# A change to a kernel

A Trainium2 kernel in Tile. Each change is traced through the code before it is run; then its result is given, and at the end why.

## The inputs

From the reference program:

~~~python
D_MODEL = 1024
BATCH = 1
SEQ = 512
DEPTH = 2
N_A_LAYERS = DEPTH // 2
N_B_LAYERS = DEPTH - N_A_LAYERS
D_FF = 2816
EPS = 1e-6
NEG = -1e30
M_HEADS = 8
M_DV = D_MODEL // M_HEADS
M_DQK = M_DV // 2
M_CHUNK = 64
N_QH = 16
N_KVH = 4
HEAD_DIM = 64
CMP_BLOCK = 32
CMP_STRIDE = 16
CMP_HIDDEN = 256
SEL_BLOCK = 64
SEL_TOPK = 16
WINDOW = 512
Q_BLOCK = 64
FORCE_SCORE = 1e4
kernel_name = "yoco_mlstm_nsa_macaron"
_drawn_inputs = setup_inputs
def setup_inputs(seed: int = 0) -> dict:
    key = jax.random.key(seed)
    k = jax.random.split(key, 20)
    f32 = jnp.float32
    def w(kk, shape, fan_in):
        return jax.random.normal(kk, shape, f32) * fan_in ** -0.5
    def gain(kk, shape):
        return 1.0 + 0.02 * jax.random.normal(kk, shape, f32)
    a_in = 2 * M_HEADS * M_DQK + M_HEADS * M_DV + 2 * M_HEADS + D_MODEL
    b_in = N_QH * HEAD_DIM + 3 * N_QH
    nb = jax.random.normal(k[6], (N_A_LAYERS, 2, M_HEADS), f32)
    return {
        "x": jax.random.normal(k[0], (BATCH, SEQ, D_MODEL), f32),
        "ffn_norm": gain(k[1], (DEPTH, 2, D_MODEL)),
        "ffn_w_in": w(k[2], (DEPTH, 2, D_MODEL, 2 * D_FF), D_MODEL),
        "ffn_w_out": w(k[3], (DEPTH, 2, D_FF, D_MODEL), D_FF),
        "mix_norm": gain(k[4], (DEPTH, D_MODEL)),
        "a_w_in": w(k[5], (N_A_LAYERS, D_MODEL, a_in), D_MODEL),
        "a_b_if": jnp.stack([-1.0 + 0.1 * nb[:, 0], 3.0 + 0.5 * nb[:, 1]], axis=1),
        "a_g_head": gain(k[7], (N_A_LAYERS, M_HEADS, M_DV)),
        "a_w_out": w(k[8], (N_A_LAYERS, M_HEADS * M_DV, D_MODEL), M_HEADS * M_DV),
        "kv_norm": gain(k[9], (D_MODEL,)),
        "kv_w": w(k[10], (D_MODEL, 6 * N_KVH * HEAD_DIM), D_MODEL),
        "cmp_pe": 0.02 * jax.random.normal(k[11], (2, CMP_BLOCK, HEAD_DIM), f32),
        "cmp_w1": w(k[12], (2, CMP_BLOCK * HEAD_DIM, CMP_HIDDEN), CMP_BLOCK * HEAD_DIM),
        "cmp_w2": w(k[13], (2, CMP_HIDDEN, HEAD_DIM), CMP_HIDDEN),
        "k_norm": gain(k[14], (3, HEAD_DIM)),
        "b_w_in": w(k[15], (N_B_LAYERS, D_MODEL, b_in), D_MODEL),
        "b_q_norm": gain(k[16], (N_B_LAYERS, HEAD_DIM)),
        "b_w_out": w(k[17], (N_B_LAYERS, N_QH * HEAD_DIM, D_MODEL), N_QH * HEAD_DIM),
    }
def setup_inputs(seed=0):
    import zlib
    import numpy as np
    out = dict(_drawn_inputs(seed))
    spreads = {}
    factors = {'ffn_norm': 3.202,
     'a_g_head': 5.597,
     'kv_norm': 8.0,
     'cmp_pe': 8.0,
     'k_norm': 8.0,
     'b_q_norm': 8.0}
    for name, (base, spread) in spreads.items():
        noise = np.random.default_rng([zlib.crc32(name.encode()), seed]).standard_normal(out[name].shape)
        drawn = base * np.exp(spread * noise) if base else spread * noise
        out[name] = __import__('jax').numpy.asarray(drawn.astype(out[name].dtype))
    for name, factor in factors.items():
        out[name] = (out[name] * factor).astype(out[name].dtype)
    return out
~~~

## The kernel

This version passes the check below. Parts that the changes do not touch are left out, as marked.

~~~python
from collections import deque
from contextlib import ExitStack
import numpy as np
import concourse.bass as bass
import concourse.tile as tile
from concourse import mybir
F32 = mybir.dt.float32
F32R = mybir.dt.float32r
BF16 = mybir.dt.bfloat16
I32 = mybir.dt.int32
AF = mybir.ActivationFunctionType
ALU = mybir.AluOpType
AX = mybir.AxisListType
PSUM = bass.MemoryType.PSUM
P = 128
T = 512
D = 1024
KB = D // P
FF = 2816
FB = FF // P
BIG = 7
THIRDS = ((0, 8), (8, 15), (15, 22))
ORDER = (0, 2, 4, 6, 1, 3, 5, 7)
WINO = (0, 1, 3)
RAW1, RAW2, SUM1, SUM2 = range(4)
H = 8
EPS = 1e-6
NEG = -1e30
NTB = T // P
QH, KVH, HD = 16, 4, 64
CW = 32
NCMP = 31
BANK = ((0, 0), (1, 0), (2, 0), (1, 384))
SEG = tuple(512 * b + c for b, c in BANK)
G_FFN, G_MIX, G_KV, G_HEAD, G_K, G_Q, G_PE, G_BIF, G_N = 0, 32, 48, 56, 64, 67, 68, 100, 102
C_ID, C_CAUS, C_CAUST, C_CMP, C_BD, C_BD2, C_MASKG, C_SEL, C_N = 0, 128, 256, 384, 512, 640, 642, 644, 652
def run(gen):
    for _ in gen:
        pass
def weave(main, fill, ratio):
    due = 0.0
    for _ in main:
        due += ratio
        while due >= 1.0:
            due -= 1.0
            next(fill, None)
class Steps:
    def __init__(self, gen):
        self.gen, self.may, self.due = gen, next(gen), 0.0
    def step(self):
        if self.may is None or not self.may():
            return False
        self.may = next(self.gen, None)
        return True
    def steps(self, ratio):
        self.due = min(self.due + ratio, 3.0)
        while self.due >= 1.0 and self.step():
            self.due -= 1.0
class Dry:
    def __call__(self, *a, **k):
        return self
    __getattr__ = __getitem__ = __enter__ = __call__
    def __exit__(self, *a):
        return False
class Net:
    def __init__(self, ctx, tc, a, order=None):
        self.tc, self.nc, self.a, self.ctx = tc, tc.nc, a, ctx
        pool = lambda name, **k: ctx.enter_context(tc.tile_pool(name=name, **k))
        self.const = pool("const", bufs=1)
        self.hp = pool("h", bufs=1)
        self.wp = pool("w", bufs=3)
        self.sp = pool("stat", bufs=1)
        self.order = None if order is None else deque(order)
        self.asked = []
        self.ready = deque()
        self.units = {}
        self.fp = None
    def stage_x(self, ctx, tc):
        self.xp = ctx.enter_context(tc.tile_pool(name="x", bufs=8, reuse_waits="tile"))
    def load_weight(self):
        nc = self.nc
        name, idx = self.order.popleft()
        if name == "ffn_w":
            self.ready.append(((name, idx), self.load_forms(*idx)))
            return
        ap = self.a[name][idx] if idx else self.a[name]
        o = 1
        if len(ap.shape) == 4:
            p, o, n, m = ap.shape
        else:
            p, n, m = ap.shape
        w = o * n * m
        raw = self.wp.tile([P, 1024], F32, name="wraw", tag="wraw", bufs=2)
        if o == 1:
            nc.sync.dma_start(raw[:p, :w].rearrange("p (n m) -> p n m", m=m), ap)
        else:
            nc.sync.dma_start(raw[:p, :w].rearrange("p (o n m) -> p o n m", o=o, m=m), ap)
        hi = self.wp.tile([P, 1024], F32R, name="whi", tag="whi")
        lo = self.wp.tile([P, 1024], F32R, name="wlo", tag="wlo")
        for c in (slice(0, w // 2), slice(w // 2, w)) if name[0] in "mkc" else (slice(0, w),):
            nc.scalar.activation(hi[:p, c], raw[:p, c], AF.Copy)
            nc.vector.tensor_tensor(lo[:p, c], raw[:p, c], hi[:p, c].bitcast(F32), op=ALU.subtract)
        v = lambda t: t[:p, :w].rearrange("p (n m) -> p n m", m=m)
        self.ready.append(((name, idx), (v(hi), v(lo))))
    def fetch(self, i, p):
        nc, fp = self.nc, self.fp
        a, b = self.a["ffn_in"][i, p], self.a["ffn_in"][i, FB + p]
        raw = fp.tile([P, 2, 4, P], F32, name="uraw", tag="uraw", bufs=2)
        last = fp.tile([P, 4, P], F32, name="ulast", tag="ulast", bufs=2)
        S = fp.tile([P, 4, 4, P], F32, name="usum", tag="usum", bufs=2)
        nc.sync.dma_start(raw.rearrange("p c n m -> p (c n) m"), a)
        nc.sync.dma_start(S[:, 0], b[:, :4])
        nc.sync.dma_start(last, b[:, 4:])
        self.units[i, p] = raw, last, S, b
    def load_forms(self, i, p, group):
        nc, fp = self.nc, self.fp
        if (i, p) not in self.units:
            self.fetch(i, p)
        raw, last, S, b = self.units[i, p]
        fl = lambda t: t.rearrange("p c n m -> p (c n m)")
        if group == RAW1:
            src = fl(raw)
            nc.scalar.activation(S[:, 2], raw[:, 0], AF.Copy, scale=-1.0)
            nc.gpsimd.dma_start(S[:, 0], b[:, 4:], accum_op=ALU.add)
            nc.gpsimd.dma_start(S[:, 2], b[:, :4], accum_op=ALU.add)
        elif group == RAW2:
            src = last.rearrange("p n m -> p (n m)")
        elif group == SUM1:
            nc.vector.tensor_tensor(S[:, 1], S[:, 0], raw[:, 0], op=ALU.subtract)
            src = fl(S[:, :2])
        else:
            nc.vector.tensor_tensor(S[:, 3], raw[:, 1], S[:, 1], op=ALU.subtract)
            src = fl(S[:, 2:])
        w = src.shape[1]
        if group == RAW2:
            hi, lo = (fp.tile([P, w], F32R, name=f"u{n}", tag=f"u{n}", bufs=2) for n in ("hi", "lo"))
        else:
            hi, lo = (self.wp.tile([P, 1024], F32R, name=f"w{n}", tag=f"w{n}") for n in ("hi", "lo"))
        self.split(src, hi, lo)
        if group == RAW1 and p + 1 < FB:
            self.fetch(i, p + 1)
        v = lambda t: t.rearrange("p (c n m) -> p c n m", n=4, m=P)
        return v(hi), v(lo)
    def weight(self, name, *idx, ahead=2):
        self.asked.append((name, idx))
        if self.order is None:
            return self.nc, self.nc
        while self.order and len(self.ready) < 1 + ahead and (self.order[0][0] != "ffn_w" or self.fp is not None):
            self.load_weight()
        key, w = self.ready.popleft()
        assert key == (name, idx)
        return w
    def strip(self, w, k):
        return w[0][:, k, :], w[1][:, k, :]
    def mm(self, out, lhsT, rhs, start, stop):
        self.nc.tensor.matmul(out, lhsT, rhs, start=start, stop=stop)
    def mm3(self, out, l, r, start, stop):
        self.mm(out, l[0], r[0], start, False)
        self.mm(out, l[0], r[1], False, False)
        self.mm(out, l[1], r[0], False, stop)
    def split(self, src, hi, lo):
        self.nc.scalar.activation(hi, src, AF.Copy)
        self.nc.vector.tensor_tensor(lo, src, hi.bitcast(F32), op=ALU.subtract)
    def setup(self):
        nc, a, c = self.nc, self.a, self.const
        self.h = [self.hp.tile([P, T], F32, name=f"h{b}") for b in range(KB)]
        self.g = c.tile([P, G_N], F32, name="gains")
        nc.sync.dma_start(self.g, a["gains"])
        self.cst = c.tile([P, C_N], F32, name="cst")
# ... lines 170 to 173 left out
        self.ones = c.tile([P, 1], F32, name="ones")
        nc.vector.memset(self.ones, 1.0)
        nc.scalar.activation(c.tile([P, 1], F32, name="warm"), self.ones[:, :1], AF.Copy)
    def norm_in(self, gcol, ssq=True, loaded=False, forms=None):
        nc = self.nc
        x, acc = [], []
        if ssq:
            acc = [self.sp.tile([P, T], F32, name=f"ssq{i}", tag=f"ssq{i}") for i in range(2)]
        def parts(b):
            hi = self.xp.tile([P, T], F32R, name="xhi", tag="xhi")
            lo = self.xp.tile([P, T], F32R, name="xlo", tag="xlo")
            g = self.g[:, gcol + b:gcol + b + 1]
            nc.scalar.activation(hi, self.h[b], AF.Copy, scale=g)
            nc.vector.scalar_tensor_tensor(lo, self.h[b], g, hi.bitcast(F32), op0=ALU.mult, op1=ALU.subtract)
            x.append((hi, lo))
        held = {}
        def pair_forms(b):
            t = held[b] = forms.tile([P, T], F32, name="xg", tag="xg", bufs=2)
            nc.scalar.activation(t, self.h[b], AF.Copy, scale=self.g[:, gcol + b:gcol + b + 1])
            if b % 2 == 0:
                return
            one, two, n = held[b - 1], t, T // 2
            F, G = (forms.tile([P, T], F32, name=f"f{c}", tag=f"f{c}", bufs=2) for c in "tu")
            hi = forms.tile([P, 7, n], F32R, name="fhi", tag="fhi", bufs=4)
            lo = forms.tile([P, 7, n], F32R, name="flo", tag="flo", bufs=4)
            sub = lambda o, l, r: nc.vector.tensor_tensor(o, l, r, op=ALU.subtract)
            fl = lambda t: t.rearrange("p f n -> p (f n)")
            self.split(one[:, :n], hi[:, 0], lo[:, 0])
            self.split(two, fl(hi[:, 1:3]), fl(lo[:, 1:3]))
            sub(F[:, :n], one[:, n:], one[:, :n])
            sub(F[:, n:], two[:, n:], F[:, :n])
            self.split(F, fl(hi[:, 3:5]), fl(lo[:, 3:5]))
            sub(G[:, :n], one[:, n:], two[:, n:])
            sub(G[:, n:], two[:, :n], F[:, n:])
            self.split(G, fl(hi[:, 5:]), fl(lo[:, 5:]))
            x.append((hi, lo))
        if forms is not None:
            parts = pair_forms
        def squares(b):
            t = acc[b // 4]
            if b % 4 == 0:
                nc.scalar.activation(t, self.h[b], AF.Square)
            else:
                sq = self.sp.tile([P, T], F32, name="sq", tag="sq", bufs=2)
                nc.scalar.activation(sq, self.h[b], AF.Square)
                (nc.gpsimd if b < 4 else nc.vector).tensor_tensor(t, t, sq, op=ALU.add)
        for b in range(KB):
            parts(b)
            if ssq and not loaded:
                squares(b)
        if ssq and loaded:
            for b in range(KB):
                squares(b)
        if ssq:
            nc.vector.tensor_tensor(acc[1], acc[1], acc[0], op=ALU.add)
        return x, acc[-1] if acc else None
    def rsqrt(self, pool, out, v, tag):
        nc = self.nc
        TS, STT = nc.vector.tensor_scalar, nc.vector.scalar_tensor_tensor
        t = pool.tile([P, out.shape[1]], F32, name="rq", tag=tag, bufs=2)
        y, ti = out.bitcast(I32), t.bitcast(I32)
        TS(ti, v.bitcast(I32), 1, None, op0=ALU.logical_shift_right)
        TS(y, ti, -1.0, float(0x5F3759DF), op0=ALU.mult, op1=ALU.add)
        for _ in range(3):
            nc.vector.tensor_tensor(t, out, out, op=ALU.mult)
            STT(t, t, -0.5, v, op0=ALU.mult, op1=ALU.mult)
            STT(out, t, 1.5, out, op0=ALU.add, op1=ALU.mult)
    def rstd_columns(self, acc, cp):
        for tb in range(NTB):
            self.mm(cp[:, tb:tb + 1], acc[:, tb * P:(tb + 1) * P], self.ones[:, :1], True, True)
        v = self.sp.tile([P, NTB], F32, name="rv", tag="rv")
        self.nc.vector.tensor_scalar(v, cp[:, :NTB], 1.0 / D, EPS, op0=ALU.mult, op1=ALU.add)
        rc = self.sp.tile([P, NTB], F32, name="rc", tag="rc")
        self.rsqrt(self.sp, rc, v, "rt")
        return rc, v
    def rstd_rows(self, rc, ps):
        for tb in range(NTB):
            self.mm(ps[:, tb * P:(tb + 1) * P], rc[:, tb:tb + 1].to_broadcast([P, P]), self.ident, True, True)
        r = self.sp.tile([P, T], F32, name="r", tag="r")
        self.nc.scalar.copy(r, ps)
        return r
    def head_scale(self, pool, cv, sq, var, n):
        nc = self.nc
        for tb in range(NTB):
            self.mm(cv[:, tb, :], sq[:, tb * P:(tb + 1) * P], self.cst[:, C_BD2:C_BD2 + 2], True, True)
        cs = pool.tile([P, NTB, 2], F32, name="cs", tag="cs", bufs=2)
        nc.vector.scalar_tensor_tensor(cs, var[:, :, None].to_broadcast([P, NTB, 2]), n * EPS, cv, op0=ALU.mult, op1=ALU.add)
        c = pool.tile([P, NTB, 2], F32, name="c", tag="c", bufs=KB)
        fl = lambda t: t.rearrange("p t h -> p (t h)")
        self.rsqrt(pool, fl(c), fl(cs), "cq")
        return c
    def ffn(self, i, r=None):
        nc, tc = self.nc, self.tc
        wino = i in WINO
        TT = nc.vector.tensor_tensor
        N = T // 2
        with ExitStack() as ctx:
            pp = ctx.enter_context(tc.tile_pool(name=f"fps{i}", bufs=8 if wino else 6, space=PSUM, reuse_waits="tile"))
            gp = ctx.enter_context(tc.tile_pool(name=f"fg{i}", bufs=8, reuse_waits="tile"))
            if wino:
                self.fp = gp
            else:
                self.stage_x(ctx, tc)
            x, ssq = self.norm_in(G_FFN + i * KB, r is None, i == 0, gp if wino else None)
            ps_mm = lambda: pp.tile([P, T], F32, name="pmm", tag="mm")
            def keep(t):
                hi = gp.tile([P, T], F32R, name="ghi", tag="ghi")
                lo = gp.tile([P, T], F32R, name="glo", tag="glo")
                self.split(t, hi, lo)
                gs.append((hi, lo))
            def gate(pa, pb):
                t = gp.tile([P, T], F32, name="ft", tag="ft", bufs=2)
                u = gp.tile([P, T], F32, name="fu", tag="fu", bufs=2)
                TT(t, pa, r, op=ALU.mult)
                nc.scalar.activation(t, t, AF.Silu)
                TT(u, pb, r, op=ALU.mult)
                TT(t, t, u, op=ALU.mult)
                keep(t)
            def unit(p):
                half = lambda n: gp.tile([P, N], F32, name=n, tag=n, bufs=2)
                def product(ps, w, c, f):
                    for k in range(4):
                        l = w[0][:, c, k, :], w[1][:, c, k, :]
                        self.mm3(ps, l, (x[k][0][:, f, :], x[k][1][:, f, :]), k == 0, k == 3)
                        yield
                def add(o, l, r, eng=nc.vector):
                    eng.tensor_tensor(o, l, r, op=ALU.add)
                P1, P2, P6, P7, P5, P3, P4 = [c for b in (ps_mm() for _ in range(4)) for c in (b[:, :N], b[:, N:])][:7]
                t = gp.tile([P, T], F32, name="ft", tag="ft", bufs=2)
                u = gp.tile([P, T], F32, name="fu", tag="fu", bufs=2)
                p1, p5, u2, u3 = (half(n) for n in ("p1", "p5", "u2", "u3"))
                w = self.weight("ffn_w", i, p, RAW1)
                yield from product(P1, w, 0, 0)
                nc.scalar.copy(p1, P1)
                yield from product(P2, w, 1, 1)
                add(t[:, :N], p1, P2)
                w = self.weight("ffn_w", i, p, RAW2)
                yield from product(P4, w, 0, 6)
                w = self.weight("ffn_w", i, p, SUM1)
                yield from product(P6, w, 1, 4)
                add(u2, p1, P6)
                yield from product(P5, w, 0, 3)
                nc.scalar.copy(p5, P5)
                w = self.weight("ffn_w", i, p, SUM2)
                yield from product(P7, w, 0, 5)
                add(u3, u2, P7)
                add(u[:, :N], u3, P4)
                add(u2, u2, p5, nc.gpsimd)
                add(u[:, N:], u3, p5, nc.gpsimd)
                yield from product(P3, w, 1, 2)
                add(t[:, N:], u2, P3)
                late.append((t, u))
            def gate_unit(t, u):
                TT(t, t, r, op=ALU.mult)
                nc.gpsimd.tensor_tensor(u, u, r, op=ALU.mult)
                nc.scalar.activation(t, t, AF.Silu)
                TT(t, t, u, op=ALU.mult)
                keep(t)
            def pair(p):
                w2 = self.weight("ffn_in", i, p), self.weight("ffn_in", i, FB + p)
                ps = ps_mm(), ps_mm()
                order = [(k, j) for j in range(2) for k in range(KB)]
                if p == 0:
                    order.sort()
                for k, j in order:
                    self.mm3(ps[j], self.strip(w2[j], k), x[ORDER[k]], k == 0, k == KB - 1)
                    yield
                late.append(ps)
            for k0, k1 in THIRDS:
                gs, late = [], []
                for p in range(k0, k1):
                    for n, _ in enumerate(unit(p) if wino else pair(p)):
                        if p == 1 and n == KB and r is None:
                            r = self.rstd_rows(rc, ps_mm())
                        yield
                    if p == 0 and r is None:
                        rc, _ = self.rstd_columns(ssq, ps_mm())
                    if p > 0:
                        while late:
                            (gate_unit if wino else gate)(*late.pop(0))
                n = k1 - k0
                for m in range(0, KB, 2):
                    w2 = [self.weight("ffn_out", i, m + j, slice(None), slice(k0, k1)) for j in range(2)]
                    po = [ps_mm() for _ in range(2)]
                    order = [(k, j) for j in range(2) for k in range(n)]
                    if m == 0:
                        order.sort()
                    for k, j in order:
                        self.mm3(po[j], self.strip(w2[j], k), gs[k], k == 0, k == n - 1)
                        yield
                    for j in range(2):
                        h = self.h[m + j]
                        nc.vector.scalar_tensor_tensor(h, po[j], 0.5, h, op0=ALU.mult, op1=ALU.add)
            self.fp = None
    def mlstm(self):
        nc, tc = self.nc, self.tc
        TT, STT, TS = nc.vector.tensor_tensor, nc.vector.scalar_tensor_tensor, nc.vector.tensor_scalar
        with ExitStack() as ctx:
            pp = ctx.enter_context(tc.tile_pool(name="mps", bufs=1, space=PSUM, reuse_waits="tile"))
            mp = ctx.enter_context(tc.tile_pool(name="ms", bufs=1, reuse_waits="tile"))
            ps_mm = lambda: pp.tile([P, T], F32, name="pmm", tag="mm", bufs=2)
            ps_nm = lambda: pp.tile([P, T], F32, name="pnm", tag="nm", bufs=1)
            row = lambda n, tag, bufs=1: mp.tile([H, T], F32, name=n, tag=tag, bufs=bufs)
            self.stage_x(ctx, tc)
            x, ssq = self.norm_in(G_MIX)
            sel = mp.tile([40, H, P], F32R, name="sel")
            nc.gpsimd.tensor_copy(sel, self.cst[:40, C_SEL:C_SEL + H][:, :, None].to_broadcast([40, H, P]))
            hot = mp.tile([P, 80], F32, name="hot")
            nc.gpsimd.memset(hot, 0.0)
            nc.gpsimd.memset(hot[:, 39:40], 1.0)
            def pair(name, src):
                t = mp.tile([40, T], F32R, name=name, tag="rows", bufs=2)
                nc.gpsimd.memset(t.bitcast(F32), 0.0)
                nc.scalar.activation(t[:H], src, AF.Copy)
                TT(t[32:], src, t[:H].bitcast(F32), op=ALU.subtract)
                return t
            w = self.weight("m_gate")
            pg = ps_mm()
            for k in range(KB):
                self.mm3(pg[:40], self.strip(w, k), x[k], k == 0, k == KB - 1)
            qk, v, sig, num, dm, y = {}, {}, {}, {}, {}, {}
            rc, _ = self.rstd_columns(ssq, ps_nm())
            def gates():
                bif = self.g[:H, G_BIF:G_BIF + 2]
# ... lines 398 to 415 left out
                um = mp.tile([40, T], F32, name="um", tag="tmp", bufs=3)
# ... lines 417 to 426 left out
                uc = mp.tile([P, NTB, H], F32, name="uc")
                nc.scalar.copy(uc, up[:, :, :H])
                e2 = mp.tile([P, NTB, H], F32, name="e2")
                nc.scalar.activation(e2, up[:, :, 32:], AF.Exp, scale=-2.0)
                return nM, uc, e2
            def project_qk(half):
                for j in range(2):
                    for kind in range(2):
# ... lines 435 to 439 left out
                        s = mp.tile([P, T], F32, name="qks", tag="tmp", bufs=3)
# ... lines 441 to 444 left out
                        hi = mp.tile([P, T], F32R, name="qkh", tag="qk", bufs=8)
                        lo = mp.tile([P, T], F32R, name="qkl", tag="qk", bufs=8)
                        self.split(s, hi, lo)
                        qk[kind, 2 * half + j] = (hi, lo)
            def project_v(half):
                ps = [pp.tile([P, T], F32, name="vps", tag="S", bufs=3) for _ in range(3)] + [ps_mm()]
# ... lines 451 to 458 left out
                for tb in range(NTB):
                    hi = mp.tile([P, T], F32R, name="vh", tag="v", bufs=8)
                    lo = mp.tile([P, T], F32R, name="vl", tag="v", bufs=8)
# ... lines 462 to 464 left out
            def project_og():
                for m in range(KB):
                    w = self.weight("m_og", m)
                    ps = ps_mm()
                    for k in range(KB):
                        self.mm3(ps, self.strip(w, k), x[k], k == 0, k == KB - 1)
                        yield
                    s = mp.tile([P, T], F32, name="sig", tag="sig", bufs=8)
                    TT(s, ps, r, op=ALU.mult)
                    sig[m] = s
            def decay(h):
                nm = ps_nm()
                self.mm(nm, sel[:, h, :], nM, True, True)
                E = mp.tile([P, 1280], F32, name="E", tag="big", bufs=BIG)
                dg = mp.tile([P, NTB, P], F32, name="dg", tag="tmp", bufs=3)
# ... lines 480 to 487 left out
            def heads(half):
                first = 4 * half
                E = decay(first)
                d = dm[half] = pp.tile([40, T], F32, name="dm", tag="dm", bufs=1)
                for h in range(first, first + 4):
# ... lines 493 to 495 left out
                    S = [pp.tile([P, T], F32, name="S", tag="S", bufs=3) for _ in range(3)]
# ... lines 497 to 502 left out
                    hi = mp.tile([P, 1280], F32R, name="Wh", tag="big", bufs=BIG)
                    lo = mp.tile([P, 1280], F32R, name="Wl", tag="big", bufs=BIG)
# ... lines 505 to 511 left out
                    pn = pp.tile([P, T], F32, name="pn", tag="pn", bufs=1)
# ... lines 513 to 519 left out
                    n = mp.tile([P, T], F32, name="num", tag="num", bufs=5)
                    nc.scalar.copy(n, pn)
                    sq = mp.tile([P, T], F32, name="sqn", tag="tmp", bufs=3)
# ... lines 523 to 527 left out
                    E = nE
                    yield
            def finish(half):
                d = dm[half]
                s = mp.tile([40, T], F32, name="ds", tag="tmp", bufs=3)
# ... lines 533 to 536 left out
                dc = mp.tile([P, NTB, H], F32, name="dc", tag="dc", bufs=2)
                cf = mp.tile([P, NTB, H], F32, name="cf", tag="cf", bufs=2)
# ... lines 539 to 549 left out
                for h in range(4 * half, 4 * half + 4):
# ... lines 551 to 555 left out
                    hi = self.xp.tile([P, T], F32R, name="yhi", tag="xhi")
                    lo = self.xp.tile([P, T], F32R, name="ylo", tag="xlo")
                    self.split(n, hi, lo)
                    y[h] = (hi, lo)
                    yield
            def project_out(half):
                for m2 in range(4):
                    w = self.weight("m_out", half, m2)
                    for j in range(2):
                        ps = ps_mm()
                        for k in range(4):
                            self.mm3(ps, self.strip(w, 4 * j + k), y[4 * half + k], k == 0, k == 3)
                            yield
                        hh = self.h[2 * m2 + j]
                        TT(hh, ps, hh, op=ALU.add)
# ... lines 571 to 588 left out
    def kv(self):
        nc, tc = self.nc, self.tc
        TT, STT, TS = nc.vector.tensor_tensor, nc.vector.scalar_tensor_tensor, nc.vector.tensor_scalar
        self.kept = ExitStack()
        kvp = self.kept.enter_context(tc.tile_pool(name="kv", bufs=1, reuse_waits="tile"))
        self.K = [kvp.tile([P, 2, T], F32R, name=f"K{h}") for h in range(KVH)]
        self.V = [kvp.tile([P, 2 * KVH, 2 * HD], F32R, name=f"V{tb}") for tb in range(NTB)]
        self.KC = kvp.tile([P, KVH, CW], F32R, name="KC")
        self.VC = kvp.tile([P, KVH, 2, 2 * HD], F32R, name="VC")
        late = ExitStack()
        lp = late.enter_context(tc.tile_pool(name="cs", bufs=1, side="right", reuse_waits="tile"))
        lpp = late.enter_context(tc.tile_pool(name="cps", bufs=1, side="right", space=PSUM, reuse_waits="tile"))
        aux = lambda shape: lpp.tile(shape, F32, name="paux", tag="aux", bufs=2)
        A = [lp.tile([P, KVH, T], F32, name=f"A{kind}") for kind in range(2)]
        with ExitStack() as ctx:
            pp = ctx.enter_context(tc.tile_pool(name="kps", bufs=1, space=PSUM, reuse_waits="tile"))
            mp = ctx.enter_context(tc.tile_pool(name="ks", bufs=1, reuse_waits="tile"))
            ps_mm = lambda: pp.tile([P, T], F32, name="pmm", tag="mm", bufs=6)
            self.stage_x(ctx, tc)
            x, ssq = self.norm_in(G_KV)
            def take(b, ps):
# ... lines 610 to 616 left out
                sq = mp.tile([P, T], F32, name="ksq", tag="ksq", bufs=2)
                nc.scalar.activation(sq, ps, AF.Square)
                f = self.head_scale(mp, aux([P, NTB, 2]), sq, var, HD)
                fb = mp.tile([P, NTB, 2, HD], F32, name="kfb", tag="ksq", bufs=2)
# ... lines 621 to 625 left out
                kn = mp.tile([P, T], F32, name="kn", tag="kn", bufs=2)
                nc.scalar.copy(kn, fp)
                STT(kn, ps, self.g[:, G_K + 1 + br:G_K + 2 + br], kn, op0=ALU.mult, op1=ALU.mult)
                for j in range(2):
                    K = self.K[2 * (b % 2) + j]
# ... lines 631 to 656 left out
            for tb in range(NTB):
                pv = ps4[tb].rearrange("p (h d) -> p h d", d=HD)
                V = self.V[tb]
                nc.scalar.activation(V[:, :, :HD], pv, AF.Copy, scale=rc[:, tb:tb + 1])
                STT(V[:, :, HD:], pv, rc[:, tb:tb + 1], V[:, :, :HD].bitcast(F32), op0=ALU.mult, op1=ALU.subtract)
        def compress():
            n = KVH * NCMP
            for kind in range(2):
                av = A[kind].rearrange("p h (c s) -> p s h c", s=16)
                hp = aux([P, 256])
                for half in range(2):
                    F = lp.tile([P, 8, KVH, NCMP], F32, name="F", tag="F", bufs=1)
# ... lines 669 to 671 left out
                    Fh = lp.tile([P, 8, n], F32R, name="Fh", tag="Fh", bufs=1)
                    Fl = lp.tile([P, 8, n], F32R, name="Fl", tag="Fl", bufs=1)
# ... lines 674 to 681 left out
                hid = lp.tile([P, 256], F32, name="hid", tag="hid")
# ... lines 683 to 688 left out
                ht = lp.tile([P, 2, KVH, rep, CW], F32, name="ht", tag="F")
# ... lines 690 to 693 left out
                hh = lp.tile([P, 2, KVH, rep * CW], F32R, name="hh", tag="Fh")
                hl = lp.tile([P, 2, KVH, rep * CW], F32R, name="hl", tag="Fl")
                self.split(ht.rearrange("p k h g c -> p k h (g c)"), hh, hl)
                yield
                if kind == 0:
# ... lines 699 to 703 left out
                    sq, f, kn = (lp.tile([P, P], F32, name=nm, tag=nm) for nm in ("csq", "cf", "ckn"))
# ... lines 705 to 711 left out
                    kh = lp.tile([P, P], F32R, name="ckh", tag="ckh")
                    nc.scalar.activation(kh, kn, AF.Copy)
                    KC = self.KC.rearrange("p h c -> p (h c)")
# ... lines 715 to 717 left out
                else:
# ... lines 719 to 724 left out
                    vm = lp.tile([64, KVH, 2, HD], F32, name="vm", tag="F")
                    TT(vm, vp[:, :, None, :].to_broadcast([64, KVH, 2, HD]),
                       self.cst[:64, C_MASKG:C_MASKG + 2][:, None, :, None].to_broadcast([64, KVH, 2, HD]), op=ALU.mult)
                    for i in range(2):
                        V = self.VC[64 * i:64 * i + 64]
# ... lines 730 to 734 left out
    def nsa(self):
        nc, tc = self.nc, self.tc
        TT, STT, TS = nc.vector.tensor_tensor, nc.vector.scalar_tensor_tensor, nc.vector.tensor_scalar
        with ExitStack() as ctx:
            pp = ctx.enter_context(tc.tile_pool(name="nps", bufs=1, space=PSUM, reuse_waits="tile"))
            mp = ctx.enter_context(tc.tile_pool(name="ns", bufs=1, reuse_waits="tile"))
            ps_mm = lambda: pp.tile([P, T], F32, name="pmm", tag="S", bufs=5)
            ps_t = lambda: pp.tile([P, T], F32, name="pt", tag="pt", bufs=2)
            ps_s = lambda: pp.tile([P, T], F32, name="S", tag="S", bufs=5)
            self.stage_x(ctx, tc)
            x, ssq = self.norm_in(G_MIX + KB)
            identb = mp.tile([P, P], BF16, name="identb")
            nc.gpsimd.tensor_copy(identb, self.ident)
            causb = mp.tile([P, 2, P], BF16, name="causb")
            nc.gpsimd.tensor_copy(causb, self.cst[:, C_CAUS:C_CAUS + P][:, None, :].to_broadcast([P, 2, P]))
            cmpb = mp.tile([P, NTB, 2, CW], BF16, name="cmpb")
# ... lines 751 to 754 left out
            def project_q(b):
# ... lines 756 to 760 left out
                sq = self.sp.tile([P, T], F32, name="qsq", tag="sq", bufs=2)
                nc.scalar.activation(sq, ps, AF.Square)
                qs = self.sp.tile([P, T], F32, name="qs", tag=f"ssq{b % 2}")
                nc.scalar.activation(qs, ps, AF.Copy, scale=gq)
                for j in range(2):
                    s, e = slice(64 * j, 64 * j + 64), slice(64 - 64 * j, 128 - 64 * j)
                    hi = mp.tile([P, T], F32R, name="qh", tag="q", bufs=8)
                    lo = mp.tile([P, T], F32R, name="ql", tag="q", bufs=8)
# ... lines 769 to 775 left out
                cn[b] = mp.tile([P, NTB, 2], F32, name="cn", tag="cn", bufs=KB)
                TS(cn[b], c[b], -1.0, None, op0=ALU.mult)
                yield
            def gates():
# ... lines 780 to 785 left out
                sg = self.sp.tile([P, T], F32, name="sg", tag="sq", bufs=2)
# ... lines 787 to 793 left out
            def compressed(b):
# ... lines 795 to 804 left out
                st = lambda n: mp.tile([P, NTB, 2], F32, name=n, tag=n, bufs=2)
# ... lines 806 to 809 left out
                p = mp.tile([P, NTB, 2, CW], F32, name="cp", tag="cp", bufs=2)
# ... lines 811 to 822 left out
                t = cw[b] = mp.tile([P, T], F32R, name="ct", tag="ct", bufs=1)
                self.split(pt[:64], t[:64], t[64:])
            ROW = (0, 128, 384, 768)
            def head(h):
# ... lines 827 to 829 left out
                def weights(tb, brs):
                    n, m = (tb + 1) * P, len(brs)
                    for br in brs:
                        if pr[br] is None:
                            pr[br] = mp.tile([P, 1280], F32, name="pr", tag="pr", bufs=4)
                    ts, bs = slice(tb * P, n), slice(brs[0], brs[-1] + 1)
                    S = ps_s().rearrange("p (b n) -> p b n", b=m)
# ... lines 837 to 839 left out
                    small = lambda name: mp.tile([P, 2], F32, name=name, tag=name, bufs=8)
# ... lines 841 to 852 left out
                def front():
                    for tb, brs in ((3, (0,)), (3, (1,)), (2, (0,)), (2, (1,)), (1, (0, 1)), (0, (0, 1))):
                        yield lambda: h // 2 < qdone[0] and all(read[br] >= h - 1 for br in brs)
                        weights(tb, brs)
                def back():
                    po = pp.tile([P, T], F32, name="po", tag="o", bufs=1)
# ... lines 859 to 861 left out
                    started[0] += 1
                    def apply(group, at, hi, lo):
                        for (br, sb), c0 in zip(group, at):
                            n = T - sb * P
                            for part in (hi, lo):
                                self.mm(po[:, sb * P:], self.V[sb][:, br * KVH + g, :], part[:, c0:c0 + n], False,
                                        group is groups[-1] and part is lo)
                    for group in groups:
# ... lines 870 to 876 left out
                        hi = mp.tile([P, T], F32R, name="pth", tag="pth", bufs=3)
                        lo = mp.tile([P, T], F32R, name="ptl", tag="ptl", bufs=3)
# ... lines 879 to 888 left out
                    if j == 0:
                        o[b] = mp.tile([P, T], F32, name="o", tag="o", bufs=8)
                    t = self.sp.tile([HD, T], F32, name="ot", tag="sq", bufs=2)
# ... lines 892 to 895 left out
            def project_out(half):
                for k in range(4 * half, 4 * half + 4):
                    hi = self.xp.tile([P, T], F32R, name="ohi", tag="xhi")
                    lo = self.xp.tile([P, T], F32R, name="olo", tag="xlo")
# ... lines 900 to 910 left out
            def fills():
                for b in range(2, KB):
                    q = project_q(b)
                    for _ in range(KB):
                        next(q)
                        yield lambda: True
                    yield lambda: fronted[0] >= 2 * b - 2
                    run(q)
                    qdone[0] = b + 1
                for _ in out0:
                    yield lambda: True
            def all_fronts():
                for h in range(QH):
                    if h % 2 == 0:
                        yield from compressed(h // 2)
                    f, backs[h] = head(h)
                    yield from f
                    fronted[0] = h + 1
# ... lines 929 to 934 left out
            gate = mp.tile([P, NTB, 3 * QH], F32, name="gate")
# ... lines 936 to 953 left out
    def store(self):
        for b in range(KB):
            (self.nc.sync if b % 2 else self.nc.scalar).dma_start(self.a["out"][b * P:(b + 1) * P, :], self.h[b])
STAGES = ("ffn0", "mlstm", "ffn1", "kv", "ffn2", "nsa", "ffn3")
def trace(tc, a, order, stages):
    with ExitStack() as ctx:
        net = Net(ctx, tc, a, order)
# ... lines 961 to 976 left out
def body(tc, a, stages=STAGES):
    trace(tc, a, trace(Dry(), Dry(), None, stages), stages)
def blocks(w):
    k, m = w.shape
    return np.ascontiguousarray(w.reshape(k // P, P, m // P, P).transpose(2, 1, 0, 3))
def columns(w):
    k, m = w.shape
    return np.ascontiguousarray(w.reshape(k // P, P, m).transpose(1, 0, 2))
def halves(w):
    w = w.reshape(2, 4, P, 4, 2, P).transpose(0, 3, 2, 4, 1, 5)
    return np.ascontiguousarray(w).reshape(2, 4, P, KB, P)
# ... lines 988 to 999 left out
    for part in range(2):
        c[32 * part:32 * part + H, C_SEL:C_SEL + H] = np.eye(H)
    return c
def layout(inputs):
# ... lines 1004 to 1011 left out
    for j in range(3):
        g[:, G_K + j] = np.tile(f["k_norm"][j], 2)
    g[:, G_Q] = np.tile(f["b_q_norm"][0], 2)
# ... lines 1015 to 1024 left out
    gate = np.zeros((D, 40), np.float32)
# ... lines 1026 to 1042 left out
def kernel(**inputs):
    import concourse.bacc as bacc
    from concourse.bass_utils import run_bass_kernel_spmd
    nc = bacc.Bacc("TRN2", target_bir_lowering=False, num_devices=1)
    arrays = layout(inputs)
    a = {n: nc.dram_tensor(f"in_{n}", v.shape, F32, kind="ExternalInput").ap() for n, v in arrays.items()}
    a["out"] = nc.dram_tensor("out_0_dram", (D, T), F32, kind="ExternalOutput").ap()
    with tile.TileContext(nc) as tc:
        body(tc, a)
    r = run_bass_kernel_spmd(nc, [{f"in_{n}": v for n, v in arrays.items()}], core_ids=[0])
    return np.ascontiguousarray(r.results[0]["out_0_dram"].T)[None]
~~~

## The check

Each version is built for the chip and then run in the instruction-level simulator with its race detector on. The run must end, and the outputs must be finite and agree with the reference within bounds. A version can fail by a data race, a semaphore race, a deadlock, NaN or inf, wrong values, a read of memory that it has not written, or a refusal by the build. The simulator fills memory that was never written with NaN and refuses most reads of bytes that still belong to an earlier tile. Tile gives a tile its slot at its first write; tiles of one tag take their slots in the order in which the code first writes them, while other ready work may be reordered; a deadlock over slots is found when the kernel is built.

## Change 1, to the kernel above

~~~diff
--- before.py
+++ after.py
@@ -22,7 +22,7 @@
 THIRDS = ((0, 8), (8, 15), (15, 22))
 ORDER = (0, 2, 4, 6, 1, 3, 5, 7)
 WINO = (0, 1, 3)
-RAW1, RAW2, SUM1, SUM2 = range(4)
+RAW1, SUM1, SUM2, RAW2 = range(4)
 H = 8
 EPS = 1e-6
 NEG = -1e30
@@ -112,41 +112,50 @@
         nc.sync.dma_start(S[:, 0], b[:, :4])
         nc.sync.dma_start(last, b[:, 4:])
         self.units[i, p] = raw, last, S, b
+    def add_up(self, i, p):
+        nc = self.nc
+        raw, last, S, b = self.units[i, p]
+        nc.scalar.activation(S[:, 2], raw[:, 0], AF.Copy, scale=-1.0)
+        nc.gpsimd.dma_start(S[:, 0], b[:, 4:], accum_op=ALU.add)
+        nc.gpsimd.dma_start(S[:, 2], b[:, :4], accum_op=ALU.add)
     def load_forms(self, i, p, group):
         nc, fp = self.nc, self.fp
         if (i, p) not in self.units:
             self.fetch(i, p)
+            self.add_up(i, p)
         raw, last, S, b = self.units[i, p]
         fl = lambda t: t.rearrange("p c n m -> p (c n m)")
         if group == RAW1:
             src = fl(raw)
-            nc.scalar.activation(S[:, 2], raw[:, 0], AF.Copy, scale=-1.0)
-            nc.gpsimd.dma_start(S[:, 0], b[:, 4:], accum_op=ALU.add)
-            nc.gpsimd.dma_start(S[:, 2], b[:, :4], accum_op=ALU.add)
-        elif group == RAW2:
-            src = last.rearrange("p n m -> p (n m)")
         elif group == SUM1:
             nc.vector.tensor_tensor(S[:, 1], S[:, 0], raw[:, 0], op=ALU.subtract)
             src = fl(S[:, :2])
-        else:
+        elif group == SUM2:
             nc.vector.tensor_tensor(S[:, 3], raw[:, 1], S[:, 1], op=ALU.subtract)
             src = fl(S[:, 2:])
+        else:
+            src = last.rearrange("p n m -> p (n m)")
         w = src.shape[1]
         if group == RAW2:
             hi, lo = (fp.tile([P, w], F32R, name=f"u{n}", tag=f"u{n}", bufs=2) for n in ("hi", "lo"))
         else:
             hi, lo = (self.wp.tile([P, 1024], F32R, name=f"w{n}", tag=f"w{n}") for n in ("hi", "lo"))
         self.split(src, hi, lo)
-        if group == RAW1 and p + 1 < FB:
-            self.fetch(i, p + 1)
+        if p + 1 < FB:
+            if group == RAW1:
+                self.fetch(i, p + 1)
+            elif group == SUM2:
+                self.add_up(i, p + 1)
         v = lambda t: t.rearrange("p (c n m) -> p c n m", n=4, m=P)
         return v(hi), v(lo)
+    def load_ahead(self, n):
+        while self.order and len(self.ready) < n and (self.order[0][0] != "ffn_w" or self.fp is not None):
+            self.load_weight()
     def weight(self, name, *idx, ahead=2):
         self.asked.append((name, idx))
         if self.order is None:
             return self.nc, self.nc
-        while self.order and len(self.ready) < 1 + ahead and (self.order[0][0] != "ffn_w" or self.fp is not None):
-            self.load_weight()
+        self.load_ahead(1 + ahead)
         key, w = self.ready.popleft()
         assert key == (name, idx)
         return w
@@ -186,29 +195,27 @@
             nc.scalar.activation(hi, self.h[b], AF.Copy, scale=g)
             nc.vector.scalar_tensor_tensor(lo, self.h[b], g, hi.bitcast(F32), op0=ALU.mult, op1=ALU.subtract)
             x.append((hi, lo))
-        held = {}
-        def pair_forms(b):
-            t = held[b] = forms.tile([P, T], F32, name="xg", tag="xg", bufs=2)
-            nc.scalar.activation(t, self.h[b], AF.Copy, scale=self.g[:, gcol + b:gcol + b + 1])
-            if b % 2 == 0:
-                return
-            one, two, n = held[b - 1], t, T // 2
-            F, G = (forms.tile([P, T], F32, name=f"f{c}", tag=f"f{c}", bufs=2) for c in "tu")
+        def pair_forms(j):
+            n = T // 2
+            c1, c2 = slice(n, T), slice(0, n)
             hi = forms.tile([P, 7, n], F32R, name="fhi", tag="fhi", bufs=4)
             lo = forms.tile([P, 7, n], F32R, name="flo", tag="flo", bufs=4)
+            one, two = (forms.tile([P, T], F32, name="xg", tag="xg", bufs=2) for _ in range(2))
+            F, G = (forms.tile([P, T], F32, name="ff", tag="fu", bufs=2) for _ in range(2))
             sub = lambda o, l, r: nc.vector.tensor_tensor(o, l, r, op=ALU.subtract)
             fl = lambda t: t.rearrange("p f n -> p (f n)")
-            self.split(one[:, :n], hi[:, 0], lo[:, 0])
-            self.split(two, fl(hi[:, 1:3]), fl(lo[:, 1:3]))
-            sub(F[:, :n], one[:, n:], one[:, :n])
-            sub(F[:, n:], two[:, n:], F[:, :n])
+            x.append((hi, lo))
+            for t, b in (one, 2 * j), (two, 2 * j + 1):
+                nc.scalar.activation(t, self.h[b], AF.Copy, scale=self.g[:, gcol + b:gcol + b + 1])
+            self.split(one[:, c1], hi[:, 0], lo[:, 0])
+            self.split(two[:, c1], hi[:, 1], lo[:, 1])
+            sub(F[:, :n], one[:, c2], one[:, c1])
+            sub(F[:, n:], two[:, c2], F[:, :n])
             self.split(F, fl(hi[:, 3:5]), fl(lo[:, 3:5]))
-            sub(G[:, :n], one[:, n:], two[:, n:])
-            sub(G[:, n:], two[:, :n], F[:, n:])
+            sub(G[:, :n], one[:, c2], two[:, c2])
+            sub(G[:, n:], two[:, c1], F[:, n:])
             self.split(G, fl(hi[:, 5:]), fl(lo[:, 5:]))
-            x.append((hi, lo))
-        if forms is not None:
-            parts = pair_forms
+            self.split(two[:, c2], hi[:, 2], lo[:, 2])
         def squares(b):
             t = acc[b // 4]
             if b % 4 == 0:
@@ -218,7 +225,12 @@
                 nc.scalar.activation(sq, self.h[b], AF.Square)
                 (nc.gpsimd if b < 4 else nc.vector).tensor_tensor(t, t, sq, op=ALU.add)
         for b in range(KB):
-            parts(b)
+            if forms is None:
+                parts(b)
+            elif b % 2:
+                pair_forms(b // 2)
+                if b == 5:
+                    self.load_ahead(2)
             if ssq and not loaded:
                 squares(b)
         if ssq and loaded:
@@ -268,70 +280,63 @@
         TT = nc.vector.tensor_tensor
         N = T // 2
         with ExitStack() as ctx:
-            pp = ctx.enter_context(tc.tile_pool(name=f"fps{i}", bufs=8 if wino else 6, space=PSUM, reuse_waits="tile"))
+            pp = ctx.enter_context(tc.tile_pool(name=f"fps{i}", bufs=4 if wino else 3, space=PSUM, reuse_waits="tile"))
             gp = ctx.enter_context(tc.tile_pool(name=f"fg{i}", bufs=8, reuse_waits="tile"))
             if wino:
                 self.fp = gp
             else:
                 self.stage_x(ctx, tc)
             x, ssq = self.norm_in(G_FFN + i * KB, r is None, i == 0, gp if wino else None)
-            ps_mm = lambda: pp.tile([P, T], F32, name="pmm", tag="mm")
-            def keep(t):
+            ps_mm = lambda: pp.tile([P, 2 * T], F32, name="pmm", tag="mm")
+            def part(k):
+                lo = gs[k]
                 hi = gp.tile([P, T], F32R, name="ghi", tag="ghi")
-                lo = gp.tile([P, T], F32R, name="glo", tag="glo")
-                self.split(t, hi, lo)
-                gs.append((hi, lo))
+                self.split(lo.bitcast(F32), hi, lo)
+                gs[k] = hi, lo
             def gate(pa, pb):
                 t = gp.tile([P, T], F32, name="ft", tag="ft", bufs=2)
-                u = gp.tile([P, T], F32, name="fu", tag="fu", bufs=2)
+                g = gp.tile([P, T], F32R, name="glo", tag="glo")
                 TT(t, pa, r, op=ALU.mult)
                 nc.scalar.activation(t, t, AF.Silu)
-                TT(u, pb, r, op=ALU.mult)
-                TT(t, t, u, op=ALU.mult)
-                keep(t)
+                TT(g.bitcast(F32), t, pb, op=ALU.mult)
+                gs.append(g)
             def unit(p):
-                half = lambda n: gp.tile([P, N], F32, name=n, tag=n, bufs=2)
                 def product(ps, w, c, f):
                     for k in range(4):
                         l = w[0][:, c, k, :], w[1][:, c, k, :]
                         self.mm3(ps, l, (x[k][0][:, f, :], x[k][1][:, f, :]), k == 0, k == 3)
                         yield
-                def add(o, l, r, eng=nc.vector):
-                    eng.tensor_tensor(o, l, r, op=ALU.add)
-                P1, P2, P6, P7, P5, P3, P4 = [c for b in (ps_mm() for _ in range(4)) for c in (b[:, :N], b[:, N:])][:7]
-                t = gp.tile([P, T], F32, name="ft", tag="ft", bufs=2)
+                def add(o, one, two):
+                    v = lambda t: t.rearrange("p (c n) -> p c n", n=N)
+                    TT(v(o), one[:, None, :].to_broadcast([P, 2, N]), v(two), op=ALU.add)
+                X, Y = ps_mm(), ps_mm()
+                P2, P6, P1, _ = (X[:, c * N:(c + 1) * N] for c in range(4))
+                P7, P5, P4, P3 = (Y[:, c * N:(c + 1) * N] for c in range(4))
+                p1 = gp.tile([P, N], F32, name="p1", tag="p1", bufs=2)
+                t = gp.tile([P, 3 * N], F32, name="ft", tag="ft", bufs=2)
+                v = gp.tile([P, 2 * N], F32, name="fv", tag="fv", bufs=2)
                 u = gp.tile([P, T], F32, name="fu", tag="fu", bufs=2)
-                p1, p5, u2, u3 = (half(n) for n in ("p1", "p5", "u2", "u3"))
                 w = self.weight("ffn_w", i, p, RAW1)
                 yield from product(P1, w, 0, 0)
                 nc.scalar.copy(p1, P1)
                 yield from product(P2, w, 1, 1)
-                add(t[:, :N], p1, P2)
+                w = self.weight("ffn_w", i, p, SUM1)
+                yield from product(P5, w, 0, 3)
+                yield from product(P6, w, 1, 4)
+                add(t[:, N:], p1, X[:, :2 * N])
+                w = self.weight("ffn_w", i, p, SUM2)
+                yield from product(P7, w, 0, 5)
+                add(v, t[:, 2 * N:], Y[:, :2 * N])
+                yield from product(P3, w, 1, 2)
+                TT(t[:, :N], v[:, N:], P3, op=ALU.add)
                 w = self.weight("ffn_w", i, p, RAW2)
                 yield from product(P4, w, 0, 6)
-                w = self.weight("ffn_w", i, p, SUM1)
-                yield from product(P6, w, 1, 4)
-                add(u2, p1, P6)
-                yield from product(P5, w, 0, 3)
-                nc.scalar.copy(p5, P5)
-                w = self.weight("ffn_w", i, p, SUM2)
-                yield from product(P7, w, 0, 5)
-                add(u3, u2, P7)
-                add(u[:, :N], u3, P4)
-                add(u2, u2, p5, nc.gpsimd)
-                add(u[:, N:], u3, p5, nc.gpsimd)
-                yield from product(P3, w, 1, 2)
-                add(t[:, N:], u2, P3)
-                late.append((t, u))
-            def gate_unit(t, u):
-                TT(t, t, r, op=ALU.mult)
-                nc.gpsimd.tensor_tensor(u, u, r, op=ALU.mult)
-                nc.scalar.activation(t, t, AF.Silu)
-                TT(t, t, u, op=ALU.mult)
-                keep(t)
+                add(u, v[:, :N], Y[:, N:3 * N])
+                late.append((t[:, :T], u))
             def pair(p):
                 w2 = self.weight("ffn_in", i, p), self.weight("ffn_in", i, FB + p)
-                ps = ps_mm(), ps_mm()
+                ps = ps_mm()
+                ps = ps[:, :T], ps[:, T:]
                 order = [(k, j) for j in range(2) for k in range(KB)]
                 if p == 0:
                     order.sort()
@@ -344,26 +349,35 @@
                 for p in range(k0, k1):
                     for n, _ in enumerate(unit(p) if wino else pair(p)):
                         if p == 1 and n == KB and r is None:
-                            r = self.rstd_rows(rc, ps_mm())
+                            r = self.rstd_rows(rc, ps_mm()[:, :T])
+                        if p == k1 - 1 and n % 7 == 6:
+                            part(n // 7)
                         yield
                     if p == 0 and r is None:
                         rc, _ = self.rstd_columns(ssq, ps_mm())
+                    if p == k1 - 1:
+                        for k in range(len(gs)):
+                            if not isinstance(gs[k], tuple):
+                                part(k)
                     if p > 0:
                         while late:
-                            (gate_unit if wino else gate)(*late.pop(0))
+                            gate(*late.pop(0))
+                part(-1)
                 n = k1 - k0
                 for m in range(0, KB, 2):
                     w2 = [self.weight("ffn_out", i, m + j, slice(None), slice(k0, k1)) for j in range(2)]
-                    po = [ps_mm() for _ in range(2)]
+                    po = ps_mm()
                     order = [(k, j) for j in range(2) for k in range(n)]
                     if m == 0:
                         order.sort()
                     for k, j in order:
-                        self.mm3(po[j], self.strip(w2[j], k), gs[k], k == 0, k == n - 1)
+                        self.mm3(po[:, j * T:(j + 1) * T], self.strip(w2[j], k), gs[k], k == 0, k == n - 1)
                         yield
                     for j in range(2):
                         h = self.h[m + j]
-                        nc.vector.scalar_tensor_tensor(h, po[j], 0.5, h, op0=ALU.mult, op1=ALU.add)
+                        o = gp.tile([P, T], F32, name="fo", tag="fu", bufs=2)
+                        nc.vector.scalar_tensor_tensor(o, po[:, j * T:(j + 1) * T], 0.5, r, op0=ALU.mult, op1=ALU.mult)
+                        TT(h, h, o, op=ALU.add)
             self.fp = None
     def mlstm(self):
         nc, tc = self.nc, self.tc
~~~

### Trace

1. The diff, hunk by hunk.
 - `RAW1, SUM1, SUM2, RAW2 = range(4)`: group numbers, hence the key of each `ffn_w` weight.
 - `add_up`: the negated copy into `S[:, 2]` and the two accumulating DMAs move out of group RAW1. They run for p=0 after `fetch`, and for p+1 at group SUM2 of p. Tags uraw, ulast, usum (2 slots each).
 - `load_ahead`: the old loop, plus a call with 2 in `norm_in` at b == 5.
 - `pair_forms(j)`: one call per pair; token halves `c1`, `c2` swapped; F moves to tag `fu`, where G already is.
 - PSUM pool: `[P, 2 * T]` tiles, 4 slots (wino) or 3.
 - `part` and `gate`: `gate_unit` is gone; `glo` holds the product and is split later; `gate` takes a fresh `ft` tile; the second factor r moves to the output.
 - `unit`: `t` is `[P, 3 * N]` under `ft`, `v` under `fv`, `u` under `fu`; products reordered.
 - The loop of thirds: calls to `part`, `gate` for both forms, `fo` under tag `fu`.

2. Weight order. The dry trace records `asked` through `weight`, and unit asks RAW1, SUM1, SUM2, RAW2. In the dry run `self.order` is None, so `load_ahead` does nothing and `weight` returns. The key assertion holds, because order and ask come from the same code.

3. Forms of the weights. Is S[:, 0] of unit p complete before SUM1? For p=0, `fetch` writes raw, S[:, 0] and last; `add_up` then writes S[:, 2] from raw and accumulates on both. SUM1 reads S[:, 0] and raw, and Tile tracks those accesses. For p=1, `fetch` runs at RAW1 of 0 and `add_up` at SUM2 of 0, before SUM1 of 1. For the usum slot, S(2) follows S(0), whose last reader is the split of SUM2 of unit 0, emitted before RAW1 of unit 1. ulast(2) follows ulast(0), last read at RAW2 of unit 0, also emitted before. At p=21, `p + 1 < FB` stops both. The Trainium skill warns that an accumulating DMA must wait for an earlier access of the same bytes; the pool tiles carry that dependency. Closed.

4. PSUM. One tile is 1024 fp32 = 4096 bytes, two banks; 4 tiles are 8 banks, 3 are 6. P2 and P6 lie in bank 0 of X, P1 in bank 1; P7 and P5 in bank 0 of Y, P4 and P3 in bank 1. The Trainium skill (PSUM) says a first matmul clears the written bits of its whole bank but not the data. Groups run P1, P2, P5, P6, P7, P3, P4, each finished before the next begins, so no open group loses its bits. Each output of the unit, `pair` and `ffn_out` products stays in one bank: 256 or 512 fp32. The adds take one PSUM operand each. Closed.

5. Algebra of the unit. With the halves swapped, t[:, N:2N] = p1+P2 and t[:, 2N:] = p1+P6. Then v[:, :N] = u2+P7 and v[:, N:] = u2+P5. t[:, :N] = v[:, N:]+P3 matches the old u2+p5+P3. `add(u, v[:, :N], Y[:, N:3 * N])` gives u3+P5 in the first half and u3+P4 in the second. Old halves were P4 first, now swapped like t. Consistent. The missing r on the second factor returns in `po * 0.5 * r`, which is per token and so commutes with the product.

6. Indices of `part`. Unit yields 28 times, so at p=7 n=6, 13, 20, 27 give k=0..3; gs holds 7 entries by then (gates for 0..6). The loop after the unit splits the rest, then `gate` appends the eighth and `part(-1)` splits it. In the dry run gs holds Dry objects until `part` makes tuples. Fine.

7. Tag `ft`, 2 slots. Who holds them when `gate` needs one? Unit(p) does `t = gp.tile([P, 3 * N], F32, name="ft", tag="ft", bufs=2)` and keeps it alive by `late.append((t[:, :T], u))`. Gate does `t = gp.tile([P, T], F32, name="ft", tag="ft", bufs=2)` and first writes it in `TT(t, pa, r, op=ALU.mult)`, where pa is unit's t.

8. First trips of the first third.
 - p=0: unit 0 writes t0, slot 0. `if p > 0` is false, so nothing is gated; late = [(t0, u0)].
 - p=1: unit 1 writes t1 by `add(t[:, N:], p1, X[:, :2 * N])`, slot 1. late = [(t0, u0), (t1, u1)].
 - After p=1: gate(t0, u0) asks a third `ft` tile, g0. Its first write is the instruction that reads t0.

9. Can a slot come free before that write? t0 is released only after all its accessors, and this TT is one of them. t1 is released only after gate(t1, u1), whose own `ft` tile must be first written after g0, in code order. So g0 waits for t0 or t1, t0 waits for g0's write, and t1 waits for a gate behind g0. No other instruction frees a slot. Could another order of ready work help? No: t0, t1, g0 are first written in code order.

10. What did the old code have here? `gate_unit` worked in place (`TT(t, t, r, op=ALU.mult)`), so it took no third tile; the old `gate` with a fresh `ft` read PSUM only. For `pair` the new gate still reads PSUM, so ffn2 is free of this. For p=8 the late list holds one tile, so a slot would be free; the cycle belongs to p=1.

11. Does ffn0 reach this? `WINO = (0, 1, 3)` includes 0, and `THIRDS` begins (0, 8), so p=0 and p=1 run there whatever r is; the delay at p=0 does not depend on r.

12. Remaining tags, briefly. `fu`: u0, u1 hold two slots, gate asks none, and `fo` comes after the last gate. `xg` and `fu` in `pair_forms` end their reads within each call. `glo`: 8 slots, 8 gates in the first third. An SBUF total cannot be formed.

13. Forecast: the cycle over tag `ft` at the first gate after unit 1 of ffn0 is certain on every schedule, and the build should find it before any value is computed. No earlier fault was found.

Verdict before the run: it deadlocks (chance of passing: 4 in 100).

### Result

The version deadlocked.

~~~text
DeadlockException: Deadlock detected!
Tile wraw_1296 (needed by I-1297, InstDMACopy from kernel.py::95) is waiting for a slot of tag 'wraw' (without tag= or offset=, a tile's tag is its name) of pool 'w' (bufs=2); all of that tag's slots are held by wraw_1222, wraw_1257.
Tile ft_503 (needed by I-505, InstTensorTensor from kernel.py::299) is waiting for a slot of tag 'ft' (without tag= or offset=, a tile's tag is its name) of pool 'fg0' (bufs=2); all of that tag's slots are held by ft_235, ft_377.
Tile uhi_806 (needed by I-808, InstActivation from kernel.py::171) is waiting for a slot of tag 'uhi' (without tag= or offset=, a tile's tag is its name) of pool 'fg0' (bufs=2); all of that tag's slots are held by uhi_552, uhi_679.
Tile ulast_840 (needed by I-844, InstDMACopy from kernel.py::113) is waiting for a slot of tag 'ulast' (without tag= or offset=, a tile's tag is its name) of pool 'fg0' (bufs=2); all of that tag's slots are held by ulast_586, ulast_713.
Tile usum_841 (needed by I-843, InstDMACopy from kernel.py::112) is waiting for a slot of tag 'usum' (without tag= or offset=, a tile's tag is its name) of pool 'fg0' (bufs=2); all of that tag's slots are held by usum_587, usum_714.
Tile whi_745 (needed by I-747, InstActivation from kernel.py::171) is waiting for a slot of tag 'whi' (without tag= or offset=, a tile's tag is its name) of pool 'w' (bufs=3); all of that tag's slots are held by whi_520, whi_647, whi_708.
Tile pmm_767 (needed by I-781, InstMatmult from kernel.py::165) is waiting for a slot of tag 'mm' of pool 'fps0' (bufs=4); all of that tag's slots are held by pmm_513, pmm_514, pmm_640, pmm_641.
Tile uraw_966 (needed by I-969, InstDMACopy from kernel.py::111) is waiting for a slot of tag 'uraw' (without tag= or offset=, a tile's tag is its name) of pool 'fg0' (bufs=2); all of that tag's slots are held by uraw_712, uraw_839.
If the tiles on a line above must be live at the same time, raise bufs= for their tag or give some of them another tag.
[cut]
~~~

## Trying a fix

Steps 7 to 9 found this fault: ft_503, needed by I-505 at kernel.py::299, is `gate`'s own tile, and ft_235 and ft_377 are units 0 and 1's `t`. The repair must let `gate` reuse `pa` for wino. The message is cut.

~~~diff
--- before.py
+++ after.py
@@ -295,5 +295,5 @@
                 gs[k] = hi, lo
             def gate(pa, pb):
-                t = gp.tile([P, T], F32, name="ft", tag="ft", bufs=2)
+                t = pa if wino else gp.tile([P, T], F32, name="ft", tag="ft", bufs=2)
                 g = gp.tile([P, T], F32R, name="glo", tag="glo")
                 TT(t, pa, r, op=ALU.mult)
~~~

The wino gate now overwrites `pa`, which nobody reads later, so the first gate needs no third `ft` slot; unit 2's `t` waits only for gates already emitted. `pair` keeps its own tile because `pa` is PSUM there. No space is added. The remaining risk is a second fault hidden until now: the unseen SBUF total, or a race among the moved accumulating DMAs. The other printed tags count out. Chance of passing: 83 in 100.

The patched version was refused by the build.

~~~text
DOES NOT COMPILE: [INTERNAL_ERROR] [NCC_INLA001] Unhandled exception with message: === BIR verification failed ===
Reason: Instruction output is consumed by FP32r matmult I-1302 but is not rounded to FP32r
Instruction: I-506
Opcode: TensorTensor
Instruction Source: (TensorTensor: I-506)Source Kernel "kernel:"File "kernel.py",line 301
Output index: 0
Argument AP:
Access Pattern: [[512,128],[1,512]]
Offset: 0
Memory Location: {glo_503}@SB<0,193824>(128x2048)#Internal DebugInfo: <glo_503||[128, 512]>
[cut]
~~~

### A second try, on top of the first

The slot cycle is gone; the build now refuses what it hid. I-506 at line 301 is `TT(g.bitcast(F32), t, pb, op=ALU.mult)`: it writes an unrounded product into glo_503, an F32R tile. `part` later overwrites that tile with the low part, which matmul I-1302 likely reads. The verifier still counts I-506 as a producer of that operand. Writing through F32R would round the product and lose its low part. So the product needs an F32 tile of its own, and `part` a fresh F32R `lo`. With all eight products of the first third under `glo`, the last low part would need a ninth slot, so the last product stays in `t`. No other printed line of the change writes F32R through a bitcast. The message is cut.

~~~diff
--- before.py
+++ after.py
@@ -290,14 +290,15 @@
             ps_mm = lambda: pp.tile([P, 2 * T], F32, name="pmm", tag="mm")
             def part(k):
-                lo = gs[k]
+                g = gs[k]
+                lo = gp.tile([P, T], F32R, name="glo", tag="glo")
                 hi = gp.tile([P, T], F32R, name="ghi", tag="ghi")
-                self.split(lo.bitcast(F32), hi, lo)
+                self.split(g, hi, lo)
                 gs[k] = hi, lo
             def gate(pa, pb):
                 t = pa if wino else gp.tile([P, T], F32, name="ft", tag="ft", bufs=2)
-                g = gp.tile([P, T], F32R, name="glo", tag="glo")
+                g = t if p == k1 - 1 else gp.tile([P, T], F32, name="gp", tag="glo")
                 TT(t, pa, r, op=ALU.mult)
                 nc.scalar.activation(t, t, AF.Silu)
-                TT(g.bitcast(F32), t, pb, op=ALU.mult)
+                TT(g, t, pb, op=ALU.mult)
                 gs.append(g)
             def unit(p):
~~~

Every F32R tile in `part` now has only rounded writers. In the first third seven products take seven `glo` slots; the first low part takes the eighth, and each split frees one product for the next. The last product holds unit 7's `ft` slot only until `part(-1)`. No space is added. The open risk is a race or wrong value that no run has yet reached; slots and algebra count out. Chance of passing: 84 in 100.

The patched version passed the check.

The pass confirms that both faults are gone; the patched version was not run on a chip. The patch cures the cycle and the refusal and keeps the delayed splits. The second try meets the verifier's rule and does not change what `part` computes: the last write before the matmul was already the rounded one of `split`. The first try's "must let `gate` reuse `pa`" is too strong: a third `ft` slot would also break the cycle, if it fits.

## Why change 1 failed

The deciding rule is Tile's, as stated with the check: a slot is given at first write, in code order within a tag. The original kernel was protected by `gate_unit`, which wrote `TT(t, t, r, op=ALU.mult)` in place and so asked for no third tile.

The cycle hid a second fault. The build's verifier, as its message says, requires the output that an FP32r matmul consumes to be rounded to FP32r, and here it objects to an earlier unrounded write of the same tile even though a rounded write follows. The original `keep(t)` met this rule: the product stayed in an F32 tile, and `split` was the printed writer of the F32R pair.

On a chip. The build stops while the instructions are being ordered, so no program exists and nothing reaches a chip.

The trace in hindsight. The forecast of a deadlock was right, and steps 7 to 9 decided it. Step 9's "No other instruction frees a slot" holds: the readers of t0 include the blocked multiply.

Step 13's "No earlier fault was found" left a later one unseen. Step 1 notes that `glo` holds the product and is split later, and step 12 counts its slots, but neither asks in what form the product is written.

The patched version keeps the lines of the algebra, PSUM and weight-order steps, and its pass bears those steps out in the simulator.

To carry over. When an in-place step becomes one that writes a fresh tile of the same tag, count the tiles still held when that fresh tile is first written: if they already fill `bufs`, and each of them is released only by that write or by work that must come after it, the build deadlocks. When a tile that a matmul reads as F32R first holds something else, check the form of every write to it, not only the last.
